# A change to a kernel

A Trainium2 kernel in raw Bass. Each change is traced through the code before it is run; then its result is given, and at the end why.

## The inputs

From the reference program:

~~~python
D_MODEL = 2048
BATCH = 1
SEQ = 256
DEPTH = 1
CTX_LEN = 256
GRID_W = 64
A_HEADS = 8
A_DK = 128
A_DV = 128
A_WIDTH = A_HEADS * A_DK
B_WIDTH = 1024
CONV_W = 3
D_FF = 5632
CHUNK = 64
EPS = 1e-6
REC_COLS = 4 * A_WIDTH
IN_COLS = REC_COLS + A_WIDTH + 3 * B_WIDTH + 2 * D_MODEL
N_META = 16
BLOCK_Q = 128
SB_HEADS = 8
SB_HEAD_DIM = 128
SB_WIDTH = SB_HEADS * SB_HEAD_DIM
DIFF_HEADS = 8
DIFF_QK_DIM = 64
DIFF_V_DIM = 2 * DIFF_QK_DIM
DIFF_QK_WIDTH = DIFF_HEADS * 2 * DIFF_QK_DIM
DIFF_WIDTH = DIFF_HEADS * DIFF_V_DIM
MIX_WIDTH = SB_WIDTH + DIFF_WIDTH
IN_SIZES = (SB_WIDTH, SB_WIDTH, SB_WIDTH, SB_WIDTH,
            DIFF_QK_WIDTH, DIFF_QK_WIDTH, DIFF_WIDTH, DIFF_WIDTH)
IN_WIDTH = 4 * SB_WIDTH + 2 * DIFF_QK_WIDTH + 2 * DIFF_WIDTH
ROPE_THETA = 500000.0
ROT_DIM = DIFF_QK_DIM // 4
RMS_EPS = 1e-6
SUBLN_EPS = 1e-5
_drawn_inputs = setup_inputs
def setup_inputs(seed=0):
    out = dict(first_inputs(seed))
    for name, value in second_inputs(seed + 1).items():
        if name != "x":
            out[name + "_2"] = value
    return out
def setup_inputs(seed=0):
    import zlib
    import numpy as np
    out = dict(_drawn_inputs(seed))
    spreads = {}
    factors = {'ctx': 8.0,
     'c_ctx': 8.0,
     'norm1_g': 6.082,
     'lb_raw': 8.0,
     'a_norm_g': 8.0,
     'norm2_g': 8.0,
     'ffn_db': 8.0,
     'norm_w_2': 3.953,
     'q_norm_w_2': 8.0,
     'k_norm_w_2': 7.693,
     'lambda_q1_2': 4.045,
     'lambda_k1_2': 2.941,
     'subln_w_2': 8.0}
    for name, (base, spread) in spreads.items():
        noise = np.random.default_rng([zlib.crc32(name.encode()), seed]).standard_normal(out[name].shape)
        drawn = base * np.exp(spread * noise) if base else spread * noise
        out[name] = __import__('jax').numpy.asarray(drawn.astype(out[name].dtype))
    for name, factor in factors.items():
        out[name] = (out[name] * factor).astype(out[name].dtype)
    return out
~~~

## The kernel

This version passes the check below. Parts that the changes do not touch are left out, as marked.

~~~python
from contextlib import ExitStack
import numpy as np
import concourse.bass as bass
from concourse import mybir
F32 = mybir.dt.float32
F32R = mybir.dt.float32r
U32 = mybir.dt.uint32
ACT = mybir.ActivationFunctionType
ALU = mybir.AluOpType
AX = mybir.AxisListType
P = 128
D = 2048
KD = D // P
T = 256
# ... lines 15 to 27 left out
PHASES = [
# ... lines 29 to 35 left out
    ("up", 22, "ssss"),
    ("down", 8, "ssssssss"),
    ("attn", 8, "ssssssss"),
# ... lines 39 to 50 left out
ITERS = {n: FIRST[n] + it for n, it, _ in PHASES}
KINDS = {n: k for n, _, k in PHASES}
VCOLS = {}
_o = 0
for _n, _w in [("norm1", KD), ("norm2", KD), ("final", KD), ("norm_2", KD), ("bmod", 6 * KD), ("lb", 32),
               ("anorm", 1), ("sconv", 24), ("dw", 9 * FF), ("db", FF), ("qn", 1), ("kn", 1),
               ("subln", 1), ("c", 2 * KD), ("lam", 4), ("sel", 2)]:
# ... lines 58 to 63 stand in the diff
    CCOLS[_n] = (_o, _w)
    _o += _w
NC1 = _o
SBQ = ((0, 0, T), (T, T - P - NMETA, P + NMETA), (2 * T - P + NMETA, T - NMETA, NMETA))
SBW = sum(w for _, _, w in SBQ)
C2COLS = {}
_o = 0
# ... lines 71 to 75 left out
CHAIN = {"v_rec": 7, "v_mix": 17, "v_merge": 4, "v_up": 16, "v_attn": 22, "a_mix": 3, "a_attn": 4}
class Chain:
    def __init__(self, eng, sem):
        self.eng, self.sem, self.base, self.n, self.start = eng, sem, 0, 0, 0
    def enter(self, i, per):
        self.per, self.n, self.start = per, 0, self.base + i * per
    def leave(self, iters, name):
        assert self.n == self.per, f"CHAIN {name} {self.n}"
        self.base += iters * self.per
        self.n, self.start = 0, self.base
# ... lines 86 to 96 left out
    def straight(self):
        self.base = self.base + self.n
        self.n, self.start = 0, self.base
def build(nc, xct, metat, crow, vec, con1, con2, wts, wdown, park, outt):
    ctx = ExitStack()
    with ctx:
# ... lines 103 to 119 stand in the diff
        LOV = at("lov", 176, [P, 16, P], F32R)
        RS1 = at("rs1", 184, [P, 2, T])
        ROW = at("row", 186, [P, 2, 4 * P])
        FG = at("fg", 152, [P, 2, HEADS, T])
        VT = at("vt", 168, [P, 2, HEADS * P])
        ST = at("st", 176, [P, 2, HEADS, P])
# ... lines 126 to 169 left out
        UP = at("up", 203.5, [P, T + 8])
# ... lines 171 to 222 left out
        hi_half, lo_half = sem("hi_half"), sem("lo_half")
        mm_half = sem("mm_half")
# ... lines 225 to 246 left out
        a_copied, cv_ready, cv_sig, s_hidden = sem("a_copied"), sem("cv_ready"), sem("cv_sig"), sem("s_hidden")
# ... lines 248 to 273 left out
            return CON2[:, o:o + w]
        def unit(ph, i, p):
            L = len(KINDS[ph])
            return UNIT0[ph] + i * L + p, UNIT0[ph] // 4 + i * (L // 4) + p // 4
        def prod_index(ph, i, p):
            k = KINDS[ph]
            n = p - k[:p].count("m")
# ... lines 281 to 286 stand in the diff
            return (AUX, ACC)[i % 2][:, 3, :]
        block = ctx.enter_context(nc.Block())
        @block.sync
        def _(sp):
            def fetch(ph, i, p):
                u, u4 = unit(ph, i, p)
                if ph == "down":
                    src = wdown[bass.ds(u - UNIT0[ph], 1)].rearrange("a p t n -> (a p) t n")
                    sp.dma_start(RAW[:, p % 4, 0:DT, :], src).then_inc(raw_full[p % 4], 16)
                else:
                    w = u if UNIT0[ph] < UNIT0["down"] else u - 64
                    src = wts[bass.ds(w, 1)].rearrange("a p t n -> (a p) t n")
                    sp.dma_start(RAW[:, p % 4, :, :], src).then_inc(raw_full[p % 4], 16)
# ... lines 300 to 309 left out
            for s in range(2):
                sp.dma_start(RAWX[:, s, 0:16, :], wts[UNIT0["rec0"] + s]).then_inc(raw_early[s], 16)
# ... lines 312 to 315 left out
            with sp.Fori(2, ITERS["mod1"]) as i:
# ... lines 317 to 328 left out
            with sp.Fori(2, ITERS["rec"]) as i:
                for p in range(len(KINDS["rec"])):
                    load("rec", i, p)
            with sp.Fori(0, ITERS["mix"]) as i:
# ... lines 333 to 336 left out
            with sp.Fori(1, ITERS["merge"]) as i:
# ... lines 338 to 341 left out
            with sp.Fori(0, ITERS["out"]) as i:
                for p in range(8):
                    load("out", i, p)
            with sp.Fori(0, ITERS["up"]) as i:
                for p in range(4):
                    load("up", i, p)
            with sp.Fori(0, ITERS["down"]) as i:
                for p in range(8):
                    load("down", i, p)
            with sp.Fori(0, ITERS["attn"]) as i:
                for p in range(8):
                    load("attn", i, p)
            with sp.Fori(0, ITERS["proj"]) as i:
# ... lines 355 to 361 left out
        def _(pool):
# ... lines 363 to 366 left out
            with pool.Fori(1, ITERS["mix"]) as i:
# ... lines 368 to 374 left out
            pool.wait_ge(bank_free, PROD0["up"])
            pool.dma_start(park, X1[:]).then_inc(x1_out, 16)
            pool.wait_ge(x1_out, 16)
            pool.wait_ge(mm_half, 2 * PROD0["down"])
            pool.dma_start(XF[:], park).then_inc(in_x1b, 16)
            pool.dma_start(METT[:], metat.rearrange("(k p) t -> p k t", p=P)).then_inc(in_meta, 16)
            pool.wait_ge(mm_half, 2 * PROD0["attn"])
# ... lines 382 to 384 left out
        def _(act):
# ... lines 386 to 389 left out
            def hi(ph, i, p):
                L = len(KINDS[ph])
                if p < L and KINDS[ph][p] == "m":
                    return
                q, slot = prod_index(ph, i, p), prod_index(ph, 0, p) % 2
                act.wait_ge(raw_full[p % 4], 16 * (unit(ph, i, p)[1] + 1))
# ... lines 396 to 402 stand in the diff
                A.preload_act_table_set(name)
            LOGEXP, SIGMOID, SILU = "natural_log_exp_and_others", "sigmoid_and_others", "silu_and_others"
            act.wait_ge(in_vec, 16)
            A.activation(CS[:], VEC[:, VCOLS["c"][0]:VCOLS["c"][0] + 2 * KD].rearrange("p (k s) -> p k s", s=2),
                         ACT.Sigmoid).then_inc(c_sig, 1)
            act.wait_ge(lb_max, 1)
# ... lines 409 to 416 left out
            def rows(i):
# ... lines 418 to 420 left out
                A.activation(ROW[:, i % 2, :], row_bank(i), ACT.Copy).then_inc(bank_free, 4)
# ... lines 422 to 428 left out
            ch.straight()
# ... lines 430 to 435 left out
            for i in range(1, ITERS["mod1"] + 1):
# ... lines 437 to 440 left out
                if i <= 2:
                    act.wait_ge(raw_early[i - 1], 16)
                    for a, b in ((0, 8), (8, 16)):
                        A.activation(HI[:, i - 1, a:b, 0:P], RAWX[:, i - 1, a:b, :], ACT.Copy).then_inc(hi_half, 1)
                if i == 3:
                    act.wait_ge(raw_early[2], 16)
                    for a, b in ((0, 8), (8, 16)):
                        A.activation(HIV[:, a:b, :], RAWV[:, a:b, :], ACT.Copy).then_inc(hi_half, 1)
            for slot in range(3):
                act.sem_inc(raw_full[slot], 16)
# ... lines 451 to 455 left out
            def rec_keys(i):
                act.wait_ge(kd_tr, 1 + i + 1)
                A.activation(KDT[:].rearrange("p a b -> p (a b)"), AUX[:, 0, :], ACT.Copy).then_inc(kdt_ready, 1)
# ... lines 459 to 462 left out
            def rec_state(i):
                act.wait_ge(s_mm, 1 + i + 1)
                A.activation(ST[:, :, bass.ds(i, 1), :].rearrange("p s a d -> p s (a d)"),
                             AUX[:, 2, 0:2 * P].rearrange("p (s d) -> p s d", s=2), ACT.Copy).then_inc(s_ready, 1)
            def rec_head(i, second=False):
                if not second:
                    hi("rec", i, 2)
# ... lines 470 to 472 left out
                hi("rec", i, 4)
                rec_gate(i, 1)
                hi("rec", i, 6)
                rec_keys(i)
                hi("rec", i, 8)
                rec_query(i)
                rec_state(i)
            hi("rec0", 0, 3)
            rec_gate(0, 0)
            rec_gate(0, 1)
            hi("rec0", 0, 4)
# ... lines 484 to 487 left out
            hi("rec", 1, 2)
            rec_keys(0)
            rec_head(1, True)
            with act.Fori(2, ITERS["rec"]) as i:
                rec_head(i)
            GSIG = 3 * HEADS
            def mix_norm(i):
# ... lines 495 to 501 left out
                for t in range(2):
                    ins = A.activation(ON[:, t, :], AUX[:, 3, t * P:(t + 1) * P], ACT.Copy, scale=SMALL[:, 8 + t:9 + t])
                ins.then_inc(on_ready, 1)
            def mix_yb_high(i):
                x = lambda d: YAB[:, d, bass.ds(i, 1), 0:T].rearrange("p a t -> p (a t)")
                act.wait_ge(bank_free, prod_index("mix", i, 3) + 1)
                A.activation(x(2), SCB[:], ACT.Copy).then_inc(yb_high, 1)
            def mix_border(i):
                act.wait_ge(tile_mm, 9 * i + LEVELS + 1)
                act.wait_ge(tile_read, 9 * i + LEVELS)
                A.activation(SC[:].rearrange("p s (t n) -> p (s t) n", t=2)[:, 1:3, :],
                             AUX[:, 1, 0:T].rearrange("p (t n) -> p t n", t=2), ACT.Copy).then_inc(tile_read, 1)
            def mix_ya_high(i):
                x = lambda d: YAB[:, d, bass.ds(i, 1), 0:T].rearrange("p a t -> p (a t)")
                act.wait_ge(ya_made, i + 1)
                A.activation(x(0), YT[:], ACT.Copy).then_inc(ya_high, 1)
            def mix_head(i, peeled):
                f = FG[:, :, bass.ds(i, 1), :].rearrange("p d a t -> p d (a t)")
                qf = QF[:, bass.ds(i, 1), :].rearrange("p a t -> p (a t)")
                hi("mix", i, 1)
# ... lines 522 to 524 left out
                A.activation(AR[:, 0:3:2, :], f, ACT.Copy)
                A.activation(QK[:, 0:3:2, :], qf.unsqueeze(1).broadcast_to([P, 2, T]), ACT.Copy)
                A.activation(QK[:, 3, :], f[:, 0, :], ACT.Copy, scale=-1.0, bias=1.0)
                A.activation(QK[:, 1, :], f[:, 1, :], ACT.Copy, scale=-1.0, bias=1.0)
                if not peeled:
                    mix_border(i - 1)
                A.activation(TT0[:, 0:2, :], f, ACT.Copy)
                A.activation(TT0[:, 2, :], f[:, 0, :], ACT.Copy).then_inc(hd_init, 1)
                if not peeled:
                    mix_yb_high(i - 1)
                hi("mix", i, 2)
# ... lines 536 to 538 left out
                hi("mix", i, 3)
# ... lines 540 to 549 left out
                A.activation(SCB[:], ACC[:, 1, 0:T], ACT.Copy).then_inc(bank_free, 1)
                tables(LOGEXP)
                hi("mix", i, 4)
                act.wait_ge(bank_free, prod_index("mix", i, 2) + 1)
                A.activation(SGG[:], UP[:, 1:T + 1], ACT.Copy, scale=vcd("sconv", HEADS + i)).then_inc(tap_ready, 1)
            tables(SILU)
            mix_head(0, True)
            with act.Fori(1, ITERS["mix"]) as i:
                ch.enter(i - 1, CHAIN["a_mix"])
                mix_head(i, False)
            ch.leave(ITERS["mix"] - 1, "a_mix")
            def merge_columns(i, peeled=False):
                ph = "merge0" if peeled else "merge"
                for jj in range(4):
                    p, after = COLUMNS0[jj:jj + 2] if peeled else (4 * jj, 4 * jj + 4)
                    b = 3 * jj
                    hi(ph, i, p + 1)
# ... lines 567 to 574 left out
                    hi(ph, i, p + 2)
# ... lines 576 to 579 left out
                    hi(ph, i, after)
            merge_columns(0, True)
            ch.straight()
            with act.Fori(1, ITERS["merge"]) as i:
                merge_columns(i)
            tables(LOGEXP)
            with act.Fori(0, ITERS["out"]) as i:
                for jj in range(4):
                    hi("out", i, 2 * jj + 2)
# ... lines 589 to 595 left out
            ch.straight()
            for g in range(4):
                act.wait_ge(n2_ready, g + 1)
                for k in range(4):
                    j = 4 * g + k
                    ins = A.activation(N2[:, 4 * (g % 2) + k, :], N2[:, 4 * (g % 2) + k, :], ACT.Identity, bias=MODV[:, 48 + j, 0:1],
# ... lines 602 to 608 stand in the diff
                    act.wait_ge(cv_ready, 1 + 2 * i + jj)
                    act.wait_ge(cv_sig, 1 + 2 * i + jj)
                    j = 2 * i + jj
                    A.activation(AT[:, 1:5, 1:GRID + 1], ACC[:, 2 * jj, 0:T].rearrange("p (r c) -> p r c", c=GRID), ACT.Copy)
# ... lines 613 to 621 stand in the diff
                    for k in range(a, b):
                        A.activation(U2[:, 0, k, NMETA:TA], XF[:, k, :], ACT.Identity, scale=AM1[:, k, 0:1]).then_inc(u2_high, 1)
                for jj in range(2):
                    tail = last and jj == 1
                    if tail:
                        act.wait_ge(in_meta, 16)
# ... lines 628 to 634 stand in the diff
                        if tail and q == 2:
                            done("down", i, 5)
                            high(10, KD - 1)
                    act.wait_ge(bank_free, prod_index("down", i, 4 * jj + 3) + 1)
                    act.wait_ge(s3_added, 1 + 2 * i + jj)
                    x = XF[:, bass.ds(2 * i + jj, 1), :].rearrange("p a t -> p (a t)")
# ... lines 641 to 647 stand in the diff
                act.wait_ge(ss3_mm, 1 + 1)
                A.activation(RTOK[:, 0:NMETA], AUX[:, 2, 0:NMETA], ACT.Ln, bias=SMALL[:, 0:1])
                A.activation(RSF[:], AUX[:, 0, 0:T], ACT.Ln, bias=SMALL[:, 0:1])
                ch.link(A.activation(RTOK[:, NMETA:TA], AUX[:, 1, 0:T], ACT.Ln, bias=SMALL[:, 22:23]))
                A.activation(RTOK[:], RTOK[:], ACT.Exp, scale=-0.5).then_inc(rs4_done, 1)
                A.activation(RSF[:], RSF[:], ACT.Exp, scale=-0.5).then_inc(rs3_done, 1)
                ch.straight()
            GSIG = GSIG + 2 * KD
            def attn_head(i, peeled):
                hi("attn", i, 1)
                if peeled:
                    second_norm()
                hi("attn", i, 2)
                act.wait_ge(d_sq, i + 1)
                hi("attn", i, 3)
# ... lines 663 to 668 left out
                hi("attn", i, 4)
                hi("attn", i, 5)
# ... lines 671 to 677 left out
                hi("attn", i, 6)
                hi("attn", i, 7)
# ... lines 680 to 688 left out
                hi("attn", i, 8)
# ... lines 690 to 692 left out
                for g, p in ((0, 6), (1, 7)):
                    act.wait_ge(bank_free, prod_index("attn", i, p) + 1)
# ... lines 695 to 697 left out
            ch.straight()
            with act.Fori(1, ITERS["attn"]) as i:
                ch.enter(i - 1, CHAIN["a_attn"])
                attn_head(i, False)
            ch.leave(ITERS["attn"] - 1, "a_attn")
            with act.Fori(0, ITERS["proj"] - 1) as i:
                for p in range(4):
                    hi("proj", i, p + 1)
            for p in range(3):
                hi("proj", ITERS["proj"] - 1, p + 1)
        @block.tensor
        def _(pe):
            for one in (kd_tr, v_tr, s_mm, o_mm, ss2_mm, ss3_mm, d_sc, dv_tr, d_av, b_z, bv_tr, b_av):
                pe.sem_inc(one, 1)
            def mm(*a, **k):
                return pe.matmul(*a, **k)
            def prod(ph, i, p, xh, xl, out, groups=None, bank_wait=None, between=None,
                     lo_at=None, inputs=None, each=1, needs=None):
                q, slot = prod_index(ph, i, p), prod_index(ph, 0, p) % 2
                if bank_wait is None:
# ... lines 718 to 723 stand in the diff
                        between()
                    pe.wait_ge(lo_half, (used(ph, i, p) if lo_at is None else lo_at) + h + 1)
                    for k in range(a, b):
                        if needs and k in needs:
                            pe.wait_ge(inputs, needs[k])
                        elif inputs and not needs and k % 4 == 0:
# ... lines 730 to 738 stand in the diff
                pe.wait_ge(raw_full[p], 16 * (u4 + 1))
                for k in range(KD):
                    j = 32 * (k % 4)
                    ins = mm(row_bank(i)[j:j + 32, p * P:(p + 1) * P], CS32[:, k, :], RAW[:, p, k, :], start=k < 4,
                             stop=k >= KD - 4, tile_position=(0, j))
                ins.then_inc(mm_half, 2)
            def turns(i):
# ... lines 746 to 748 left out
                for p in range(4):
                    ins = mm(AUX[:, 1 + i % 2, 2 * p:2 * p + 2], ROW[:, i % 2, p * P:(p + 1) * P], vc("sel", 0, 2), start=True, stop=True)
                ins.then_inc(col_mm, 1)
            pe.wait_ge(c_silu, 1)
            xch, xcl = (lambda k: HX[:, 0:3:2, k, 0:T]), (lambda k: HX[:, 1:4:2, k, 0:T])
# ... lines 754 to 757 left out
            def early_step(s, k, high, low):
# ... lines 759 to 761 left out
                mm(o, high, xch(k), start=k == 0, stop=False)
                mm(o, high, xcl(k), start=False, stop=False)
                ins = mm(o, low, xch(k), start=False, stop=k == KD - 1)
                if k == KD - 1:
                    ins.then_inc(mm_half, 2)
            def early(k):
                pe.wait_ge(hx_ready, k + 1)
                for s in range(2):
                    early_step(s, k, HI[:, s, k, 0:P], LO[:, s, k, 0:P])
                if k >= LAG:
                    early_step(2, k - LAG, HIV[:, k - LAG, :], LOV[:, k - LAG, :])
            for i in range(ITERS["mod1"]):
                for p in range(4):
# ... lines 775 to 777 left out
                    if i == 0 and p == 3:
                        pe.wait_ge(sq1_read, 4)
                        mm(AUX[:, 0, :], ONESR[:], SS1[:].rearrange("p s t -> p (s t)"), start=True, stop=True).then_inc(ss1_mm, 1)
# ... lines 781 to 803 left out
            def rec_state(i):
# ... lines 805 to 807 left out
                for d in range(2):
                    for t in range(2):
                        ins = mm(AUX[:, 2, d * P:(d + 1) * P], KDT[:, 2 * d + t, :], VCT[:, t, :], start=t == 0, stop=t == 1)
                ins.then_inc(s_mm, 1)
            def rec_query(ph, i, p, between=None):
                prod(ph, i, p, lambda k: HX[:, 0, k, 0:T], lambda k: HX[:, 1, k, 0:T], lambda k: ACC[:, 3, 0:T],
# ... lines 814 to 827 left out
            with pe.Fori(2, ITERS["rec"]) as i:
# ... lines 829 to 832 left out
            def mix_level(i, l):
# ... lines 834 to 836 left out
                for t in range(2):
                    far = t if l < LEVELS - 1 else 1 - t
                    ins = mm(AUX[:, l % 2, t * P:(t + 1) * P], k[:, t * P:(t + 1) * P], q[:, far * P:(far + 1) * P],
                             start=True, stop=True)
                ins.then_inc(tile_mm, 1)
            def mix_same(i):
                pe.wait_ge(ks_ready, i + 1)
                pe.wait_ge(ya_ready, i)
                for t in range(2):
                    ins = mm(AUX[:, 2, t * P:(t + 1) * P], KS[:, t * P:(t + 1) * P], QK[:, 0, t * P:(t + 1) * P], start=True, stop=True)
                ins.then_inc(tile_mm, 1)
            def mix_outputs(i):
# ... lines 849 to 851 left out
                for t in range(2):
                    o = AUX[:, 3, t * P:(t + 1) * P]
                    for s in range(2):
                        mm(o, SC[:, s, t * P:(t + 1) * P], VT[:, s, bass.ds(i * P, P)], start=s == 0, stop=False)
                    for d in range(2):
                        ins = mm(o, QS[:, d, t * P:(t + 1) * P], ST[:, d, bass.ds(i, 1), :].rearrange("p a d -> p (a d)"),
                                 start=False, stop=d == 1)
                ins.then_inc(o_mm, 1)
            def mix_turn(i, last=False):
                pe.wait_ge(on_ready, i + 1)
                if not last:
# ... lines 863 to 866 left out
            def mix_head(i, peeled):
                xh, xl = (lambda k: HX[:, 0, k, 0:T]), (lambda k: HX[:, 1, k, 0:T])
                prod("mix", i, 0, xh, xl, lambda k: ACC[:, 0, 0:T], between=None if peeled else lambda: mix_level(i - 1, 7))
# ... lines 870 to 873 left out
                prod("mix", i, 1, xh, xl, lambda k: ACC[:, 1, 0:T], between=lambda: mix_level(i, 1))
# ... lines 875 to 877 left out
                prod("mix", i, 2, xh, xl, lambda k: ACC[:, 2, 0:T], between=lambda: mix_level(i, 3))
                mix_level(i, 4)
                prod("mix", i, 3, xh, xl, lambda k: ACC[:, 3, 0:T], between=lambda: mix_level(i, 5))
                mix_level(i, 6)
            mix_head(0, True)
            with pe.Fori(1, ITERS["mix"]) as i:
                mix_head(i, False)
            def merge_columns(i, peeled=False):
                xh, xl = (lambda k: HX[:, 0, k, 0:T]), (lambda k: HX[:, 1, k, 0:T])
                ph = "merge0" if peeled else "merge"
                for jj in range(4):
                    p, b = COLUMNS0[jj] if peeled else 4 * jj, 3 * jj
                    first = peeled and jj == 0
                    prod(ph, i, p, xh, xl, lambda k: ACC[:, b % 4, 0:T],
                         between=(lambda: mix_level(HEADS - 1, 7)) if first else None)
                    if first:
                        mix_outputs(HEADS - 1)
                    prod(ph, i, p + 1, xh, xl, lambda k: ACC[:, (b + 1) % 4, 0:T])
                    if first:
                        mix_turn(HEADS - 1, True)
                        pe.wait_ge(yb_ready, 1 + HEADS)
                    prod(ph, i, p + 2, lambda k: YAB[:, 2 - 2 * (k // 8), k % 8, 0:T], lambda k: YAB[:, 3 - 2 * (k // 8), k % 8, 0:T],
                         lambda k: ACC[:, (b + 2) % 4, (1 - k // 8) * T:(2 - k // 8) * T], lambda k: (k % 8 == 0, k % 8 == 7),
                         between=(lambda: pe.wait_ge(ya_ready, 1 + HEADS)) if first else None)
            merge_columns(0, True)
            with pe.Fori(1, ITERS["merge"]) as i:
                merge_columns(i)
            with pe.Fori(0, ITERS["out"]) as i:
# ... lines 906 to 909 left out
            mm(AUX[:, 0, 0:T], ONESR[:], S2[:], start=True, stop=False)
            pe.wait_ge(sq2_done, 1 + KD)
            mm(AUX[:, 0, 0:T], ONESR[:], SQ2[:, 1, :], start=False, stop=True).then_inc(ss2_mm, 1)
            with pe.Fori(0, ITERS["up"]) as i:
                for p in range(4):
                    prod("up", i, p, lambda k: HXU[:, 0, k, 0:T], lambda k: HXU[:, 1, k, 0:T], lambda k: ACC[:, p, 0:T],
                         inputs=hx2_ready if p == 0 else None)
            with pe.Fori(0, ITERS["down"]) as i:
                for jj in range(2):
                    for q in range(4):
                        p = 4 * jj + q
                        u = prod_index("down", i, p)
                        if jj == 0:
                            pe.wait_ge(s_hidden, 1 + DT * (q + 1))
                        prod("down", i, p, lambda k: SH[:, DT * q + k, 0:T], lambda k: SL[:, DT * q + k, 0:T],
                             lambda k: ACC[:, jj, 0:T], lambda k: (q == 0 and k == 0, q == 3 and k == DT - 1),
                             bank_wait=u - 4 if q == 0 else False)
            def last_squares():
                pe.wait_ge(sqm_sum, 1)
                mm(AUX[:, 2, 0:NMETA], ONESR[:], SQMS[:], start=True, stop=True)
                pe.wait_ge(s3_added, 1 + KD)
                for m in range(2):
                    mm(AUX[:, m, 0:T], ONESR[:], S3[:, m, :], start=True, stop=False)
                pe.wait_ge(sq3_done, 1 + KD)
                pe.wait_ge(sq3f_done, 1 + KD)
                for m in range(2):
                    ins = mm(AUX[:, m, 0:T], ONESR[:], SQ3[:, 1, m, :], start=False, stop=True)
                ins.then_inc(ss3_mm, 1)
            def attn_head(i, peeled):
                def proj(p, meta, between=None, inputs=None, needs=None, bank_wait=None):
                    a = 0 if meta else NMETA
                    prod("attn", i, p, lambda k: U2[:, 0, k, a:TA], lambda k: U2[:, 1, k, a:TA],
# ... lines 942 to 947 left out
                if peeled:
                    proj(0, False, between=last_squares, inputs=u2_ready, needs={k: k + 1 for k in range(KD)},
                         bank_wait=PROD0["attn"] - 4)
# ... lines 951 to 955 left out
                if peeled:
                    pe.wait_ge(lam_prod, 1)
                    pe.wait_ge(at_const, 1)
                    mm(AUX[:, 3, 0:2], ONEP[:], SMALL[:, 14:16], start=True, stop=True).then_inc(lam_mm, 1)
# ... lines 960 to 964 left out
                mm(AUX[:, 0, 0:TA], c2("blk64"), DR[:, 0, :], start=True, stop=True)
                mm(AUX[:, 1, 0:TA], c2("blk64"), DR[:, 1, :], start=True, stop=True).then_inc(d_ms, 1)
                proj(3, False)
                pe.wait_ge(bank_free, prod_index("attn", i, 2) + 1)
# ... lines 969 to 971 left out
                for c in range(2):
                    r = slice(64 * c, 64 * c + 64)
                    mm(AUX[:, c, 0:P + NMETA], DQK[r, 0, NMETA:NMETA + P], DQK[r, 1, 0:P + NMETA], start=True, stop=True)
                    ins = mm(AUX[:, c, P + NMETA:P + NMETA + TA], DQK[r, 0, NMETA + P:TA], DQK[r, 1, :], start=True, stop=True)
# ... lines 976 to 978 left out
                for key, (a, q, w) in enumerate(SBQ):
                    ins = mm(AUX[:, 1, a:a + w], SKF[:, key * P:(key + 1) * P], SQF[:, q:q + w], start=True, stop=True)
# ... lines 981 to 994 left out
                mm(AUX[:, 0, 0:T], DVT[:, 0, :], WTS[:, NMETA + P:NMETA + P + T], start=True, stop=False)
                mm(AUX[:, 0, T - P - NMETA:T], DVT[:, 1, :], WTS[:, 0:NMETA + P], start=False, stop=False)
                mm(AUX[:, 0, T - NMETA:T], DVT[:, 2, :], WTS[:, SBW - NMETA:SBW], start=False, stop=True).then_inc(d_av, 1)
                pe.wait_ge(bank_free, prod_index("attn", i, 5) + 1)
# ... lines 999 to 1002 left out
                mm(AUX[:, 1, 0:SBW], c2("tri"), LZ[:], start=True, stop=False)
                mm(AUX[:, 1, q:T], ONEP[:], LZ[:, a1:a1 + w], start=False, stop=False)
                mm(AUX[:, 1, q:q + 2 * w].rearrange("p (a b) -> p a b", b=w)[:, :, w - NMETA:w], ONEP[:],
# ... lines 1006 to 1008 left out
                mm(AUX[:, 2, 0:T], ON128[:], OD[:], start=True, stop=True).then_inc(d_oms, 1)
                proj(7, False)
                pe.wait_ge(b_a, i + 1)
                mm(AUX[:, 3, 0:T], SVT[:, 0, :], AZ[:, 0:T], start=True, stop=False)
                mm(AUX[:, 3, q:T], SVT[:, 1, :], AZ[:, a1:a1 + w], start=False, stop=False)
                mm(AUX[:, 3, T - NMETA:T], SVT[:, 2, :], AZ[:, a2:a2 + NMETA], start=False, stop=True).then_inc(b_av, 1)
            attn_head(0, True)
            with pe.Fori(1, ITERS["attn"]) as i:
                attn_head(i, False)
            head_order = {0: 2 * HEADS - 1, KD - 2: 2 * HEADS, KD - 1: 1 + 2 * HEADS}
            with pe.Fori(0, ITERS["proj"]) as i:
# ... lines 1020 to 1023 left out
        def _(dve):
# ... lines 1025 to 1027 left out
            ch = Chain(dve, v_chain)
            link, mark = ch.link, ch.mark
            def lo(ph, i, p, only=(0, 1)):
                L = len(KINDS[ph])
                if p < L and KINDS[ph][p] == "m":
                    return
                s, slot = prod_index(ph, i, p) - ROWS1, prod_index(ph, 0, p) % 2
# ... lines 1035 to 1041 stand in the diff
            def mod_unit(ph, i, p, col, row):
                dve.wait_ge(raw_full[p % 4], 16 * (unit(ph, i, p)[1] + 1))
                w = RAW[:, p % 4].rearrange("p k n -> p (k n)")
                V.scalar_tensor_tensor(w, w, 1.0, row[:], ALU.mult, ALU.mult,
                                       accum_out=MODV[:, bass.ds(col, 1), 0:1].rearrange("p a b -> p (a b)")
                                       ).then_inc(lo_half, 2)
            def split_small(dst_hi, dst_lo, src, ready=None):
# ... lines 1049 to 1083 left out
            def inputs(j):
                dve.wait_ge(h1_aff, j + 1)
                hh, hl = HX[:, 0:3:2, j, 0:T], HX[:, 1:4:2, j, 0:T]
# ... lines 1087 to 1104 left out
            for i in range(1, ITERS["mod1"]):
# ... lines 1106 to 1109 left out
                if i <= 2:
                    for h, (a, b) in enumerate(((0, 8), (8, 16))):
                        dve.wait_ge(hi_half, 2 * (i - 1) + h + 1)
                        if h:
                            dve.wait_ge(lo_half, 2 * i - 1)
                        V.tensor_tensor(LO[:, i - 1, a:b, 0:P], RAWX[:, i - 1, a:b, :], HI[:, i - 1, a:b, 0:P].bitcast(F32),
                                        ALU.subtract).then_inc(lo_half, 1)
                if i == 3:
                    for h, (a, b) in enumerate(((0, 8), (8, 16))):
                        dve.wait_ge(hi_half, 4 + h + 1)
# ... lines 1120 to 1123 left out
            ch.straight()
            def rec_head(i, peeled):
# ... lines 1126 to 1134 left out
                if peeled:
                    lo("rec0", i, 3)
                    gate(0)
                    gate(1)
                    lo("rec0", i, 4)
                else:
                    m(0)
                    lo("rec", i, 2)
                    gate(0)
                    m(1)
                    lo("rec", i, 4)
# ... lines 1146 to 1156 left out
                if not peeled:
                    m(2)
                    lo("rec", i, 6)
# ... lines 1160 to 1172 left out
                if not peeled:
                    lo("rec", i, 8)
# ... lines 1175 to 1178 left out
            ch.straight()
            with dve.Fori(1, ITERS["rec"]) as i:
                ch.enter(i - 1, CHAIN["v_rec"])
                rec_head(i, False)
            ch.leave(ITERS["rec"] - 1, "v_rec")
            GSIG = 3 * HEADS
            link(V.memset(UP[:], 0.0))
            ch.straight()
# ... lines 1187 to 1204 left out
            def tile_copy(i, n):
                need = 9 * i + n + 1
                free = 1 + i if n == 0 else 9 * i + n
                if not isinstance(i, int):
# ... lines 1209 to 1216 left out
            def mix_head(i, peeled):
                def level(l):
# ... lines 1219 to 1226 left out
                    elif not peeled:
# ... lines 1228 to 1243 left out
                lo("mix", i, 1)
# ... lines 1245 to 1252 left out
                lo("mix", i, 2)
# ... lines 1254 to 1260 left out
                lo("mix", i, 3)
# ... lines 1262 to 1270 left out
                lo("mix", i, 4)
# ... lines 1272 to 1286 left out
            ch.straight()
            with dve.Fori(1, ITERS["mix"]) as i:
                ch.enter(i - 1, CHAIN["v_mix"])
                mix_head(i, False)
            ch.leave(ITERS["mix"] - 1, "v_mix")
            def merge_columns(i, peeled=False):
                ph = "merge0" if peeled else "merge"
                for jj in range(4):
                    p, after = COLUMNS0[jj:jj + 2] if peeled else (4 * jj, 4 * jj + 4)
                    b, j = 3 * jj, 4 * i + jj
                    first = peeled and jj == 0
                    if first:
                        mix_yb_low(HEADS - 1)
                    lo(ph, i, p + 1)
                    lo(ph, i, p + 2)
                    if first:
# ... lines 1303 to 1307 left out
                    if first:
# ... lines 1309 to 1312 left out
                    lo(ph, i, after)
# ... lines 1314 to 1326 left out
            ch.straight()
            with dve.Fori(1, ITERS["merge"]) as i:
                ch.enter(i - 1, CHAIN["v_merge"])
                merge_columns(i)
            ch.leave(ITERS["merge"] - 1, "v_merge")
# ... lines 1332 to 1334 left out
            with dve.Fori(0, ITERS["out"]) as i:
                for jj in range(4):
                    j = 4 * i + jj
                    mod_unit("out", i, 2 * jj + 1, 5 * KD + j, CROWB)
                    lo("out", i, 2 * jj + 2)
# ... lines 1340 to 1346 left out
            dve.wait_ge(bank_free, PROD0["up"])
            dve.wait_ge(lo_half, used("up", 0, 0))
# ... lines 1349 to 1354 left out
                                    RS2[:].unsqueeze(1).broadcast_to([P, 4, T]), ALU.mult).then_inc(n2_ready, 1)
                if g > 0:
                    n = N2[:, 4 * ((g - 1) % 2):4 * ((g - 1) % 2) + 4, :]
                    dve.wait_ge(h2_aff, g)
                    split_small(HXU[:, 0, 4 * g - 4:4 * g, 0:T], HXU[:, 1, 4 * g - 4:4 * g, 0:T], n).then_inc(hx2_ready, 1)
                    dve.wait_ge(hx2_ready, g)
# ... lines 1361 to 1368 stand in the diff
                        return AT[:, r:r + 4, c:c + GRID], vcd("dw", FF * (3 * r + c) + j)
                    lo("up", i, 2 * jj + 1)
                    dve.wait_ge(s_hidden, 1 + j)
                    taps = [(r, c) for r in range(3) for c in range(3) if (r, c) != (1, 1)]
                    acc4 = [t[:].rearrange("p (r c) -> p r c", c=GRID) for t in (CV2, CV)]
                    dve.wait_ge(a_copied, j + 1)
                    a, w = tap(*taps[0])
                    V.tensor_scalar(acc4[0], a, w, None, ALU.mult).then_inc(bank_free, 1)
                    for n, rc in enumerate(taps[1:], 1):
                        a, w = tap(*rc)
                        if n == 4:
                            lo("up", i, 2 * jj + 2, (0,))
                        if n == 2:
                            dve.wait_ge(bank_free, prod_index("up", i, 2 * jj) + 1)
                        elif n > 2:
                            ch.wait_but_last()
                        mark(V.scalar_tensor_tensor(acc4[n % 2], a, w, acc4[n % 2], ALU.mult, ALU.add))
# ... lines 1386 to 1398 stand in the diff
            V.memset(S3[:], 0.0).then_inc(zero_set, 1)
            V.tensor_tensor(AM1[:, :, 0], vc("final", 0, KD), vc("norm_2", 0, KD), ALU.mult)
            link(V.tensor_tensor(AM1[:, :, 1], vc("final", 0, KD), vc("final", 0, KD), ALU.mult))
            V.tensor_scalar(AM1[:, :, 1], AM1[:, :, 1], EPS, None, ALU.add).then_inc(fn_ready, 1)
            ch.straight()
            o = VCOLS["lam"][0]
# ... lines 1405 to 1407 left out
            def down_columns(i, last=False):
                def low(a, b):
                    for k in range(a, b):
                        dve.wait_ge(u2_high, k + 1)
                        V.scalar_tensor_tensor(U2[:, 1, k, NMETA:TA], XF[:, k, :], AM1[:, k, 0:1],
                                               U2[:, 0, k, NMETA:TA].bitcast(F32), ALU.mult, ALU.subtract).then_inc(u2_ready, 1)
                for jj in range(2):
                    j = 2 * i + jj
                    tail = last and jj == 1
                    for q in range(4):
                        if tail and q == 2:
                            done("down", i, 5)
                            low(0, 3)
                        if tail and q == 3:
                            done("down", i, 6)
                            low(3, 6)
                            lo("down", i, 8, (0,))
# ... lines 1425 to 1431 stand in the diff
                            dve.wait_ge(sq3_done, 1 + j)
                            dve.wait_ge(sq3f_done, 1 + j)
                            dve.wait_ge(s3_added, 1 + j)
                            V.tensor_tensor(S3[:], S3[:], SQ3[:, 1 - jj], ALU.add).then_inc(s3_added, 1)
                        if tail and q == 0:
                            dve.wait_ge(sqm_done, 1)
                            V.tensor_reduce(SQMS[:], SQM[:].rearrange("p k t -> p t k"), AX.X, ALU.add).then_inc(sqm_sum, 1)
                            V.tensor_tensor(METB[:], METT[:], vc("norm_2", 0, KD).unsqueeze(2).broadcast_to([P, KD, NMETA]), ALU.mult)
                    done("down", i, 4 * jj + 3)
                    dve.wait_ge(in_x1b, 16)
                    xf = XF[:, bass.ds(j, 1), :].rearrange("p a t -> p (a t)")
                    g2 = MODV[:, bass.ds(80 + j, 1), 0:1].rearrange("p a b -> p (a b)")
                    V.scalar_tensor_tensor(xf, ACC[:, jj, 0:T], g2, xf, ALU.mult, ALU.add).then_inc(bank_free, 4)
                    if tail:
                        low(12, 15)
                    dve.wait_ge(bank_free, prod_index("down", i, 4 * jj + 3) + 1)
                    dve.wait_ge(s3_added, 1 + 2 * i + jj)
                    V.scalar_tensor_tensor(SQ3[:, jj, 1, :], xf, AM1[:, bass.ds(j, 1), 1:2].rearrange("p a b -> p (a b)"), xf,
# ... lines 1450 to 1456 stand in the diff
                dve.wait_ge(u2_ready, KD)
                V.tensor_copy(U2[:, 0, :, 0:NMETA], METB[:]).then_inc(met_ready, 1)
                dve.wait_ge(met_ready, 1)
                V.tensor_tensor(U2[:, 1, :, 0:NMETA], METB[:], U2[:, 0, :, 0:NMETA].bitcast(F32), ALU.subtract).then_inc(met_ready, 1)
                V.memset(ONEP[:], 1.0)
                V.memset(ON128[:], 1.0 / P).then_inc(at_const, 1)
# ... lines 1463 to 1466 left out
                ch.straight()
# ... lines 1468 to 1474 left out
            def attn_head(i, peeled):
                def take(p, dst, n):
                    done("attn", i, p)
# ... lines 1478 to 1481 left out
                lo("attn", i, 1)
# ... lines 1483 to 1488 left out
                lo("attn", i, 2)
                take(1, DQK[:, 1, :], TA)
                dve.wait_ge(bank_free, prod_index("attn", i, 1) + 1)
                V.tensor_tensor(DR[:], DQK[:], DQK[:], ALU.mult).then_inc(d_sq, 1)
                lo("attn", i, 3)
# ... lines 1494 to 1498 left out
                lo("attn", i, 4)
# ... lines 1500 to 1514 left out
                lo("attn", i, 5)
# ... lines 1516 to 1522 left out
                lo("attn", i, 6)
# ... lines 1524 to 1545 left out
                lo("attn", i, 7)
# ... lines 1547 to 1556 left out
                lo("attn", i, 8)
# ... lines 1558 to 1576 left out
            ch.straight()
            with dve.Fori(1, ITERS["attn"]) as i:
                ch.enter(i - 1, CHAIN["v_attn"])
                attn_head(i, False)
            ch.leave(ITERS["attn"] - 1, "v_attn")
# ... lines 1582 to 1586 left out
            with dve.Fori(0, ITERS["proj"] - 1) as i:
                for p in range(4):
                    lo("proj", i, p + 1)
                    put(i, p)
            for p in range(4):
                if p < 3:
                    lo("proj", ITERS["proj"] - 1, p + 1)
# ... lines 1594 to 1681 left out
~~~

## The check

Each version is built for the chip and then run in the instruction-level simulator with its race detector on. The run must end, and the outputs must be finite and agree with the reference within bounds. A version can fail by a data race, a semaphore race, a deadlock, NaN or inf, wrong values, a read of memory that it has not written, or a refusal by the build. The simulator fills memory that was never written with NaN and refuses most reads of bytes that still belong to an earlier tile. The race detector takes semaphore waits and drains, with what follows from them, as order. Queue order serves between TensorE's matmuls and transposes, except in the row-tile case below; on another engine it does not order a compute instruction's write after an earlier compute instruction's read, whatever the distance. It also counts as data races, when nothing orders them, two engines on one PSUM bank and 32-partition quadrant, reads included; two matmuls from different row tiles of one tiling mode into one bank and quadrant; and two Pool instructions in which different Q7 cores both read or both write the same 16 partitions, the cores being counted from each operand's start partition. A wait on an engine's compute instruction covers its earlier compute instructions. Most reads of SBUF or PSUM bytes last written under another tensor's name are refused, padding included.

## Change 1, to the kernel above

~~~diff
--- before.py
+++ after.py
@@ -58,6 +58,8 @@
     VCOLS[_n] = (_o, _w)
     _o += _w
 NVEC = _o
+METAS = (1, 2, 4, 5)
+SLOT_GAP = 64
 CCOLS = {}
 _o = 0
 for _n, _w in [("ident", P), ("masks", 8 * P)]:
@@ -103,17 +105,22 @@
         base = 8320
         def at(name, kb, shape, dt=F32):
             return nc.alloc_sbuf_tensor_at(name, shape, dt, offset=base + int(kb * 1024))
+        def slots(name, kb):
+            t = at(name, kb, [P, 2, 16 * P + SLOT_GAP], F32R)
+            return t[:, :, 0:16 * P].rearrange("p s (k n) -> p s k n", n=P)
         def sem(name):
             return ctx.enter_context(nc.semaphore(name))
         RAW = at("raw", 0, [P, 4, 16, P])
-        HI = at("hi", 32, [P, 2, 16, P], F32R)
-        LO = at("lo", 49, [P, 2, 16, P], F32R)
-        HX = at("hx", 66.1875, [P, 4, KD, T], F32R)
+        HI = slots("hi", 32.25)
+        LO = slots("lo", 49)
+        HIM = slots("him", 32.1875)
+        LOM = slots("lom", 48.9375)
+        HX = at("hx", 66.0625, [P, 4, KD, T], F32R)
         YAB = at("yab", 100.1875, [P, 4, HEADS, T], F32R)
         XC = at("xc", 136, [P, 2, KD, T])
         SQ1 = at("sq1", 168, [P, 2, 4, 2, T])
         SS1 = at("ss1", 202, [P, 2, T])
-        RAWX = at("rawx", 49.5, [P, 2, 17, P])
+        RAWX = at("rawx", 49.25, [P, 2, 17, P])
         CS32 = at("cs32", 190, [P, KD, 32])
         RAWV = at("rawv", 176, [P, 16, P])
         HIV = at("hiv", 168, [P, 16, P], F32R)
@@ -281,6 +288,8 @@
             return PROD0[ph] + i * (len(k) - k.count("m")) + n
         def used(ph, i, p):
             return 2 * (unit(ph, i, p)[0] - UNIT0["rec0"])
+        def halves_of(ph, p):
+            return (HIM, LOM) if ph == "attn" and p in METAS else (HI, LO)
         def halves(ph):
             return ((0, DH), (DH, DT)) if ph == "down" else ((0, 8), (8, 16))
         def row_bank(i):
@@ -396,7 +405,7 @@
                 for h, (a, b) in enumerate(halves(ph) if p < L else ((0, 8), (8, 16))):
                     need = 2 if ph == "down" and p == L else h + 1
                     act.wait_ge(mm_half, 2 * (q - 2) + need)
-                    A.activation(HI[:, slot, a:b, 0:P], RAW[:, p % 4, a:b, :], ACT.Copy).then_inc(hi_half, 1)
+                    A.activation(halves_of(ph, p)[0][:, slot, a:b, 0:P], RAW[:, p % 4, a:b, :], ACT.Copy).then_inc(hi_half, 1)
             def done(ph, i, p):
                 act.wait_ge(mm_half, 2 * prod_index(ph, i, p) + 2)
             def tables(name):
@@ -602,7 +611,7 @@
                                        scale=AM2[:, j:j + 1])
                 ins.then_inc(h2_aff, 1)
             tables(SILU)
-            with act.Fori(0, ITERS["up"]) as i:
+            def up_columns(i, last=False):
                 for jj in range(2):
                     hi("up", i, 2 * jj + 1)
                     done("up", i, 2 * jj)
@@ -613,9 +622,16 @@
                     A.activation(CV[:], ACC[:, 2 * jj, 0:T], ACT.Identity, scale=vcd("dw", 4 * FF + j),
                                  bias=vcd("db", j)).then_inc(a_copied, 1)
                     hi("up", i, 2 * jj + 2)
-                    act.wait_ge(cv_ready, 1 + 2 * i + jj + 1)
+                    if not (last and jj == 1):
+                        act.wait_ge(cv_ready, 1 + 2 * i + jj + 1)
                     act.wait_ge(s_hidden, 1 + j)
+                    if last and jj == 1:
+                        hi("down", 0, 1)
+                        act.wait_ge(cv_ready, 1 + 2 * i + jj + 1)
                     A.activation(S1[:], CV[:], ACT.Silu).then_inc(cv_sig, 1)
+            with act.Fori(0, ITERS["up"] - 1) as i:
+                up_columns(i)
+            up_columns(ITERS["up"] - 1, True)
             tables(LOGEXP)
             def down_columns(i, last=False):
                 def high(a, b):
@@ -628,7 +644,8 @@
                         A.activation(SQM[:], METT[:], ACT.Square).then_inc(sqm_done, 1)
                         act.wait_ge(fn_ready, 1)
                     for q in range(4):
-                        hi("down", i, 4 * jj + q + 1)
+                        if not (isinstance(i, int) and i == 0 and jj == 0 and q == 0):
+                            hi("down", i, 4 * jj + q + 1)
                         if tail and q == 1:
                             done("down", i, 4)
                             high(0, 10)
@@ -641,7 +658,8 @@
                     if tail:
                         high(KD - 1, KD)
                     A.activation(SQ3[:, jj, 0, :], x, ACT.Square).then_inc(sq3_done, 1)
-            with act.Fori(0, ITERS["down"] - 1) as i:
+            down_columns(0)
+            with act.Fori(1, ITERS["down"] - 1) as i:
                 down_columns(i)
             down_columns(ITERS["down"] - 1, True)
             def second_norm():
@@ -718,6 +736,7 @@
                     pe.wait_ge(bank_free, q - 3)
                 elif bank_wait is not False:
                     pe.wait_ge(bank_free, bank_wait)
+                high, low = halves_of(ph, p)
                 n = halves(ph)[1][1]
                 for h, (a, b) in enumerate(halves(ph)):
                     if h and between:
@@ -730,9 +749,9 @@
                             pe.wait_ge(inputs, each * (k // 4 + 1))
                         first, last = groups(k) if groups else (k == 0, k == n - 1)
                         o = out(k)
-                        mm(o, HI[:, slot, k, 0:P], xh(k), start=first, stop=False)
-                        mm(o, HI[:, slot, k, 0:P], xl(k), start=False, stop=False)
-                        ins = mm(o, LO[:, slot, k, 0:P], xh(k), start=False, stop=last)
+                        mm(o, high[:, slot, k, 0:P], xh(k), start=first, stop=False)
+                        mm(o, high[:, slot, k, 0:P], xl(k), start=False, stop=False)
+                        ins = mm(o, low[:, slot, k, 0:P], xh(k), start=False, stop=last)
                     ins.then_inc(mm_half, 1)
             def rows(i, p):
                 u, u4 = unit("mod1", i, p)
@@ -1035,7 +1054,8 @@
                 for h in only:
                     a, b = (halves(ph) if p < L else ((0, 8), (8, 16)))[h]
                     dve.wait_ge(hi_half, 2 * s + h + 1)
-                    V.tensor_tensor(LO[:, slot, a:b, 0:P], RAW[:, p % 4, a:b, :], HI[:, slot, a:b, 0:P].bitcast(F32),
+                    high, low = halves_of(ph, p)
+                    V.tensor_tensor(low[:, slot, a:b, 0:P], RAW[:, p % 4, a:b, :], high[:, slot, a:b, 0:P].bitcast(F32),
                                     ALU.subtract).then_inc(lo_half, 1)
             def done(ph, i, p):
                 dve.wait_ge(mm_half, 2 * prod_index(ph, i, p) + 2)
@@ -1361,8 +1381,7 @@
             ch.straight()
             dve.wait_ge(x1_out, 16)
             V.memset(AT[:], 0.0).then_inc(cv_ready, 1)
-            with dve.Fori(0, ITERS["up"]) as i:
-                ch.enter(i, CHAIN["v_up"])
+            def up_columns(i, last=False):
                 for jj in range(2):
                     j = 2 * i + jj
                     def tap(r, c):
@@ -1386,13 +1405,20 @@
                     ch.wait()
                     V.tensor_tensor(CV[:], CV[:], CV2[:], ALU.add).then_inc(cv_ready, 1)
                     lo("up", i, 2 * jj + 2, (1,))
+                    if last and jj == 1:
+                        lo("down", 0, 1)
                     dve.wait_ge(cv_sig, 1 + j + 1)
                     done("up", i, 2 * jj + 1)
                     V.tensor_tensor(CV2[:], ACC[:, 2 * jj + 1, 0:T], S1[:], ALU.mult).then_inc(bank_free, 1)
                     dve.wait_ge(bank_free, prod_index("up", i, 2 * jj + 1) + 1)
                     o = lambda t: t[:, bass.ds(j, 1), 0:T].rearrange("p a t -> p (a t)")
                     split_small(o(SH), o(SL), CV2[:]).then_inc(s_hidden, 1)
-            ch.leave(ITERS["up"], "v_up")
+            with dve.Fori(0, ITERS["up"] - 1) as i:
+                ch.enter(i, CHAIN["v_up"])
+                up_columns(i)
+            ch.leave(ITERS["up"] - 1, "v_up")
+            up_columns(ITERS["up"] - 1, True)
+            ch.straight()
             dve.wait_ge(cv_sig, 1 + FF)
             dve.wait_ge(s_hidden, 1 + FF)
             V.memset(SQ3[:, 1], 0.0)
@@ -1425,7 +1451,7 @@
                             low(6, 8)
                             lo("down", i, 8, (1,))
                             low(8, 12)
-                        else:
+                        elif not (isinstance(i, int) and i == 0 and jj == 0 and q == 0):
                             lo("down", i, 4 * jj + q + 1)
                         if q == 0:
                             dve.wait_ge(zero_set, 2)
@@ -1450,7 +1476,8 @@
                                            ALU.mult, ALU.mult).then_inc(sq3f_done, 1)
                     if tail:
                         low(15, 16)
-            with dve.Fori(0, ITERS["down"] - 1) as i:
+            down_columns(0)
+            with dve.Fori(1, ITERS["down"] - 1) as i:
                 down_columns(i)
             down_columns(ITERS["down"] - 1, True)
             def second_norm():
~~~

### Trace

1. Hunks in order.
- Constants: `METAS = (1, 2, 4, 5)`, `SLOT_GAP = 64`.
- Layout: `HI`, `LO` become gapped views. New names `HIM`, `LOM` lie over them, 64 bytes lower. `HX` and `RAWX` move down.
- `halves_of(ph, p)` picks `HIM`/`LOM` for attn p in METAS.
- ACT `hi` writes the picked high tensor.
- ACT up is peeled at its last trip, with `hi("down", 0, 1)` pulled ahead of the last Silu. ACT down drops that one call and peels trip 0.
- PE `prod` reads the picked pair.
- DVE `lo` writes and reads the picked pair.
- DVE up and down get the same peel and early `lo("down", 0, 1)`; chain `v_up` is left one trip earlier, then `ch.straight()`.

2. Layout in bytes, relative to `base`. One slot is 2112 * 4 = 8448 bytes, of which 8192 are used.
- HI: slot 0 33024..41216, slot 1 41472..49664.
- HIM: slot 0 32960..41152, slot 1 41408..49600.
- LO: slot 0 50176..58368, slot 1 58624..66816.
- LOM: slot 0 50112..58304, slot 1 58560..66752.
RAW ends at 32768 and HX starts at 67648. HIM's allocation ends at 49856, below LOM at 50112. No slot touches the other slot under either name.

3. HX ends at 130.0625 KiB, and its first two planes end at 98.0625, below YAB at 100.1875. RAWX is 49.25 + 17 = 66.25 KiB and so crosses HX's start. Are those bytes used? Only `0:16` of each slot is loaded: slot 0 ends at 57.25, slot 1 spans 57.75..65.75. The overlap is padding that nothing accesses.

4. Early low halves: LO slot 0 half 0 writes 49..53 KiB and reads RAWX 49.25..53.25. The write trails the read by 256 bytes. Slot 1 writes from 57.25 and reads from 57.75, trailing by 512. Half 0's write stops below half 1's source (53.25). LO slot 0 ends at 57, below RAWX slot 1. ACT's read of the same RAWX half is covered by `hi_half`. For DVE, fp32 two-tensor work stays in 1x mode, as the Trainium skill's page "VectorE: DVE Perf Modes" states, so the split-half order of the 2-port modes does not apply. Closed.

5. Operands: the slice of the free dimension followed by a split into k and n keeps dim 0 as partitions, and all starts are multiples of 4. Each HIM slot half is written by ACT before DVE and PE read it under that name, and each LOM half by DVE before PE. p = 8 in `hi("attn", i, 8)` is not in METAS, and neither is the p = 0 that reads it, so both say HI.

6. Up peel, last trip i = 21, jj = 1. ACT issues `hi("up", i, 4)` (down's first product), then `hi("down", 0, 1)`, whose q-2 is up's p = 3. It waits for both halves of that product. Can PE run it? It needs `lo("up", i, 3)`, issued at the top of jj = 1, and `bank_free` >= q-3, which concerns earlier banks. Neither needs the Silu that is now behind the `hi`. DVE's `lo("down", 0, 1)` waits on `hi_half` before it waits for `cv_sig`, while ACT has no wait there on that DVE instruction. `cv_ready` is incremented before the `lo`. No cycle appears.

7. Counts: `hi_half` and `lo_half` each still receive two increments for down p = 1, after those for down p = 0. Both engines skip the old call under the same test, `i == 0 and jj == 0 and q == 0` with an integer i. In `Fori(1, ...)` nothing is skipped. `v_up` advances 21 trips, and the peeled trip's chain count is added by `straight()`. The down slot halves (0, DH) and (DH, DT) replace (0, 8), (8, 16); DH's value is left out, but the same `hi` waits served this product before the move.

8. Now the shared slots in attn, by halves of eight 512-byte tiles. For slot 0:
- HIM half 0: 32960..37056; half 1: 37056..41152.
- HI half 0: 33024..37120; half 1: 37120..41216.
HI half 0 therefore covers 37056..37120, the first 64 bytes of HIM half 1 (tile k = 8, columns 0 to 15). LO and LOM overlap in the same way. Does every HI write after a HIM product in its slot wait for that product's second half?

9. The wait is `act.wait_ge(mm_half, 2 * (q - 2) + need)` with `need = h + 1`. At h = 0 it is 2(q-2)+1: only the first half of q-2 has been multiplied. With one name that was enough between two attn products, because half 0 lay only on half 0. The HIM to HI successions are 1→3, 4→6 and 5→7. The 0→2 and 3→5 successions are HI to HIM: HIM half 0 ends at 37056, below HI half 1, so they are safe. 2→4 stays in HIM.

10. Succession 1→3: before `hi("attn", i, 3)` ACT executes `act.wait_ge(d_sq, i + 1)`. DVE increments `d_sq` on the square that follows `take(1, ...)`, and `take` begins with `done("attn", i, 1)`, a wait for 2*prod+2. Both halves of p = 1 are finished, so this one is ordered.

11. Succession 5→7: `hi("attn", i, 7)` directly follows `hi("attn", i, 6)`. Number attn i = 0 products from Q: hi 6 waits for mm_half 2(Q+4)+1 and then +2. hi 7 at h = 0 waits for 2(Q+5)+1. Second-half matmuls of p = 5, k = 8, still read `high[:, slot, 8, 0:P]` at HIM slot 1 bytes 45504..45568. HI slot 1 half 0 is 41472..45568, so ACT writes those bytes. The `raw_full` wait concerns RAW slot 3 and does not cover the multiplication of p = 5.

12. Could an earlier ACT wait cover it? Lines 671 to 677, between hi 5 and hi 6, are left out. To cover p = 5 they would have to wait for something after its second half. PE issues proj(3), then the diff scores into AUX banks 0 and 1, and later the SKF scores. The place of proj(4) and proj(5) is in omitted lines. A wait on the diff scores would prove p = 3 complete, not p = 5. No printed line supplies the order for 4→6 or 5→7.

13. The low side depends on the same wait: `lo` writes LO half 0 once `hi_half` reports HI half 0, and LO half 0 covers the first 64 bytes of LOM half 1. PE's third matmul at k = 8 may not yet have read it. DVE's own in-order waits there are also partly left out. On the chip the stationary tile for k = 8 could receive columns of another product. In the simulator, the unordered write against a TensorE read is a data race; were the write to land first, the read would be of bytes under another name.

14. Weighing. The peel, the counts, the RAWX shift and the space close. The 64-byte skew between the names breaks the per-half release in attn. It is safe at 1→3 through `d_sq`, and has no printed order at 4→6 and 5→7. The race detector needs only the absence of order, so it should report in the first attn head, before a wrongly named read or a wrong value counts. The reservation is the omitted ACT block, which could hold a later wait. The forecast is a data race between ACT's HI half 0 write (and DVE's LO write) and PE's reads of HIM/LOM tile 8.

Verdict before the run: it fails with a data race (chance of passing: 14 in 100).

### Result

The version failed with a data race.

~~~text
RaceCondition: Single-core race (core 0)
WRITE(hi_50) without proper synchronization with prior op READ(him_52) which is PE instruction #13628, but this WRITE is only synchronized with PE instructions through #13626.
Prior Instruction I-7485 :  PE Matmult out=[dt.float32@acc_set+512:[[2048, 128], [1, 272]]] in=[dt.float32r@u2_76_set+7680:[[10240, 128], [1, 272]], dt.float32r@him_52_set+3136:[[4224, 128], [1, 128]]] start_tensor_calc=False stop_tensor_calc=False tile_size=(128, 128) tile_position=(0, 0) 
Current Instruction I-2664 : ACT Activation wait:S[mm_half]>=635 out=[dt.float32r@hi_50_set+2112:[[4224, 128], [1, 1024]]] in=[dt.float32@raw_49_set+6144:[[8192, 128], [1, 1024]], 0, 1, 0] func=ActivationFunctionType.Copy  update:S[hi_half]++1
~~~

## Trying a fix

Steps 9 and 11 found it: ACT's HI write at +2112 waits only for `mm_half` 635, while PE #13628 still reads HIM +3136, slot 1, tile 8. The first half must await both halves at 5→7, and likewise at 4→6 and 1→3; `need` supplies that.

~~~diff
--- before.py
+++ after.py
@@ -404,5 +404,6 @@
                 act.wait_ge(raw_full[p % 4], 16 * (unit(ph, i, p)[1] + 1))
                 for h, (a, b) in enumerate(halves(ph) if p < L else ((0, 8), (8, 16))):
-                    need = 2 if ph == "down" and p == L else h + 1
+                    skewed = ph == "attn" and p not in METAS and p - 2 in METAS
+                    need = 2 if skewed or (ph == "down" and p == L) else h + 1
                     act.wait_ge(mm_half, 2 * (q - 2) + need)
                     A.activation(halves_of(ph, p)[0][:, slot, a:b, 0:P], RAW[:, p % 4, a:b, :], ACT.Copy).then_inc(hi_half, 1)
~~~

For attn p = 3, 6 and 7 both HI halves now wait for the whole previous product of the slot. `lo` follows through `hi_half`, so LO over LOM is ordered too. No count or space changes. The second half already had this wait directly behind the first, and `lo` takes both halves in a row, so no new cycle appears. HI to HIM stays safe by the 64-byte direction. A fault hidden later in attn or proj remains the main risk. Chance of passing: 90 in 100.

The patched version passed the check.

The pass confirms that the wait for both halves closes the reported race, and the patch cures the fault while keeping the change whole; the patched version was not run on a chip. "and likewise at 4→6 and 1→3" claims too much: `act.wait_ge(d_sq, i + 1)` already orders 1→3, and 4→6 rests on left-out lines. Given up is the first-half copy's overlap with the second half of the slot's previous product at p = 7, and at p = 6 if left-out lines did not already rule it out.

## Why change 1 failed

The deciding rule is the check's: a write must be ordered, by waits or drains and what follows from them, after every earlier read of its bytes on another engine, under whichever name they were read. Before the change one name covered each slot in attn, so between two attn products a first half lay only on a first half, and the per-half `mm_half` wait was enough. The Trainium skill's page "Trainium Architecture — The Big Picture" calls unsynced concurrent access to the same memory a real hazard, so a chip could load wrong weights if PE lags (not run).

The trace in hindsight. The forecast was right. Step 11 decided it, supported by steps 8 and 9: it named p = 5 against p = 7, slot 1, tile 8, and the wait on `mm_half` for a first half only. The message's `raw_49_set+6144` is RAW slot 3, so the write is for p = 3 or p = 7, and step 10 rules out p = 3. Step 12 held back over left-out ACT lines between hi 5 and hi 6; the message shows that they did not cover the reported pair. The pair 4→6 comes earlier and was not reported, so left-out lines likely order it. Step 13's low-side overlap was not reported either; in the patched version it follows through `hi_half`. Step 7 leaned on the unprinted `DH`; the patched version keeps the peel, the early calls and the moved `HX` and `RAWX`, so those doubts are settled for the check.

To carry over. When two tensor names are laid over the same slots at a skewed offset, compare the byte range of each separately released half under both names, and check that each write is ordered, by its own wait or an earlier one, after the reads of every half it touches.
